# A change to a kernel

A Trainium2 kernel in Tile. Each change is traced through the code before it is run; then its result is given, and at the end why.

## The inputs

From the reference program:

~~~python
D_MODEL = 1024
BATCH = 1
SEQ = 1024
DEPTH = 2
CTX_LEN = 256
GRID_W = 64
CHUNK = 64
EPS = 1e-6
MLSTM_HEAD_DIM = 128
MLSTM_WIDTH = D_MODEL // 2
MLSTM_HEADS = MLSTM_WIDTH // MLSTM_HEAD_DIM
S5_WIDTH = D_MODEL - MLSTM_WIDTH
S5_GROUP = 16
S5_GROUPS = S5_WIDTH // S5_GROUP
S5_STATE = 64
GDN_HEAD_DIM = 128
GDN_WIDTH = D_MODEL
GDN_HEADS = GDN_WIDTH // GDN_HEAD_DIM
FFN_HIDDEN = ((8 * D_MODEL + 3 * 256 - 1) // (3 * 256)) * 256
EVEN_IN = 4 * MLSTM_WIDTH + 4 * MLSTM_HEADS + S5_WIDTH
ODD_IN = 4 * GDN_WIDTH + 4 * GDN_HEADS
kernel_name = "hybrid_mlstm_s5_gdn_prefix_dit"
~~~

The reference program's inputs, by name, type and shape:

~~~text
x: float32 [1, 1024, 1024]
c: float32 [1, 1024]
ctx: float32 [1, 256, 1024]
c_ctx: float32 [1024]
ada_w: float32 [2, 1024, 6144]
ada_b: float32 [2, 6144]
norm1_w: float32 [2, 1024]
norm2_w: float32 [2, 1024]
ffn_w1: float32 [2, 1024, 2816]
ffn_w3: float32 [2, 1024, 2816]
ffn_w2: float32 [2, 2816, 1024]
final_norm_w: float32 [1024]
ev_w_in: float32 [1, 1024, 2576]
ev_i_bias: float32 [1, 2, 4]
ev_f_bias: float32 [1, 2, 4]
ev_head_norm_w: float32 [1, 512]
ev_lam_re: float32 [1, 2, 32, 64]
ev_lam_im: float32 [1, 2, 32, 64]
ev_log_dt: float32 [1, 2, 32]
ev_b_re: float32 [1, 2, 32, 64, 16]
ev_b_im: float32 [1, 2, 32, 64, 16]
ev_c_re: float32 [1, 2, 32, 16, 64]
ev_c_im: float32 [1, 2, 32, 16, 64]
ev_d: float32 [1, 512]
ev_w_glu: float32 [1, 512, 1024]
ev_w_out: float32 [1, 1024, 1024]
od_w_in: float32 [1, 1024, 4128]
od_conv_w: float32 [1, 3, 3, 1, 3072]
od_a_log: float32 [1, 2, 8]
od_dt_bias: float32 [1, 2, 8]
od_head_norm_w: float32 [1, 1024]
od_w_out: float32 [1, 1024, 1024]
~~~

## The kernel

This version passes the check below. Parts that the changes do not touch are left out, as marked.

~~~python
from contextlib import ExitStack
import concourse.bass as bass
import concourse.tile as tile
from concourse import mybir
F32 = mybir.dt.float32
F32R = mybir.dt.float32r
BF16 = mybir.dt.bfloat16
I32 = mybir.dt.int32
AF = mybir.ActivationFunctionType
ALU = mybir.AluOpType
AX = mybir.AxisListType
PSUM = bass.MemoryType.PSUM
DRAM = bass.MemoryType.DRAM
P = 128
D = 1024
KB = D // P
NCTX = 256
NLAT = 1024
T = NCTX + NLAT
NCH = T // P
CHUNKS = [(0, 256), (256, 512), (768, 512)]
EPS = 1e-6
BIG = -1.0e30
# ... lines 24 to 29 stand in the diff
        self.tc = tc
        self.nc = tc.nc
        self.ins = ins
        self.out = out
        self.dumps = dumps or {}
        self.stop = stop
# ... lines 36 to 38 left out
    def pool(self, name, bufs=1, space=None, st=None, other=False):
        if other:
            self.tc.swap_default_side()
            try:
                return self.pool(name, bufs, space, st)
            finally:
                self.tc.swap_default_side()
        kw = {} if space is None else {"space": space}
        if space is not DRAM:
            kw["reuse_waits"] = "tile"
        return (st or self.ctx).enter_context(self.tc.tile_pool(name=name, bufs=bufs, **kw))
    def tri(self, out, fill_keep, fill_else, base, chan, step, op):
        nc = self.nc
        nc.gpsimd.memset(out, fill_keep)
        nc.gpsimd.affine_select(out=out, in_=out, pattern=[[step, out.shape[-1]]], compare_op=op,
                                fill=fill_else, base=base, channel_multiplier=chan)
    def constants(self):
        nc, c = self.nc, self.const
        self.ident = c.tile([P, P], F32, name="ident")
# ... lines 58 to 68 left out
        for _ in range(iters):
# ... lines 70 to 72 left out
    def load_w(self, w, r0, kb, c0, n=P, scale=None, pool=None):
        nc = self.nc
        raw = self.wraw.tile([P, KB * P], F32, name="w_raw")[:, :kb * n].rearrange("p (k n) -> p k n", n=n)
# ... lines 76 to 86 left out
    def mm3(self, ps, lhs, rhs, first, last):
        (lh, ll), (rh, rl) = lhs, rhs
        mm = self.nc.tensor.matmul
        mm(ps, lh, rh, start=first, stop=False)
        mm(ps, lh, rl, start=False, stop=False)
        mm(ps, ll, rh, start=False, stop=last)
    def dense(self, w, rhs, kb, n, c0=0, order=None, mid=0):
# ... lines 94 to 99 left out
    def cond_prepare(self):
        nc, ins = self.nc, self.ins
        with self.tc.tile_pool(name="cp", bufs=1) as cp:
# ... lines 103 to 121 left out
            nr = cp.tile([64, P], F32, name="n_rows")
# ... lines 123 to 136 left out
        for _ in self.cond_steps(i, m):
# ... lines 138 to 152 left out
        pt = self.psm.tile([P, 512], F32, name="a_pt", tag="pm")
# ... lines 154 to 157 left out
        bias = self.adab[:, i, m * 8:(m + 1) * 8].rearrange("p (j h) -> p j h", h=2).unsqueeze(3)
# ... lines 159 to 168 left out
    def norm_rstd(self, ssum_cols, n, scale=1.0 / D):
        nc = self.nc
        v = self.small.tile([P, 16], F32, name="nv")
        nc.vector.tensor_scalar(out=v[:, :n], in0=ssum_cols, scalar1=scale, scalar2=EPS, op0=ALU.mult, op1=ALU.add)
        y = self.small.tile([P, 16], F32, name="ny")
        self.rsqrt(y[:, :n], v[:, :n], self.small, [P, n])
        return y[:, :n]
# ... lines 176 to 189 left out
        sq = self.ntmp.tile([P, 512], F32, name="ntmp")[:, :n]
# ... lines 191 to 204 left out
    def norm_part(self, i, s, ci, o, n, hs, rstd=None):
# ... lines 206 to 231 left out
        for _ in range(n):
# ... lines 233 to 235 left out
        for _ in self.side:
# ... lines 237 to 240 left out
        return self.tc.manual_schedule(engines={e.PE, e.Activation, e.DVE, e.Pool})
# ... lines 242 to 258 left out
        for ci, (t0, n) in enumerate(CHUNKS):
# ... lines 260 to 276 left out
    FWD = list(range(NCH))
    BWD = [1, 0] + list(range(NCH - 1, 1, -1))
    def even_consts(self):
# ... lines 280 to 287 left out
        self.identb = c.tile([P, P], BF16, name="identb")
        nc.vector.tensor_copy(self.identb, self.ident)
        self.maskb = []
        for r in range(2):
            f = self.small.tile([P, P], F32, name="mk_f")
            nc.gpsimd.memset(f, 0.0)
            nc.gpsimd.affine_select(out=f, in_=f, pattern=[[1 - 2 * r, P]], compare_op=ALU.is_ge,
                                    fill=BIG, base=0, channel_multiplier=2 * r - 1)
# ... lines 296 to 298 left out
    def onehot(self, out, row):
        nc = self.nc
        nc.gpsimd.memset(out, 0.0)
        nc.gpsimd.affine_select(out=out, in_=out, pattern=[[0, out.shape[-1]]], compare_op=ALU.not_equal,
                                fill=1.0, base=-row, channel_multiplier=1)
# ... lines 304 to 313 left out
    def mlstm_gates(self, hs, gk):
        nc, ins = self.nc, self.ins
        tmp = ExitStack()
        gp = self.pool("mgt", 1, st=tmp)
        w_in = ins["ev_w_in"][0]
        raw = gp.tile([P, KB, 16], F32, name="wg_raw")
# ... lines 320 to 329 left out
        bias = gp.tile([P, 1], F32, name="g_bias")
# ... lines 331 to 335 left out
        for ci, (t0, n) in enumerate(CHUNKS):
# ... lines 337 to 339 left out
        for c0 in range(0, NCH, 4):
# ... lines 341 to 362 left out
        bcol = gk.tile(S, F32, name="g_b")
# ... lines 364 to 378 left out
        for c0 in range(0, NCH, 4):
            k = min(4, NCH - c0)
            pt = self.psm.tile([P, 512], F32, name="g_pt", tag="pm")
            for c in range(k):
                nc.tensor.transpose(pt[:64, c * P:(c + 1) * P], bp[:, c0 + c].rearrange("p r x -> p (r x)"), self.ident)
            nc.scalar.copy(out=brow[:, c0 * P:(c0 + k) * P], in_=pt[:64, :k * P])
        d0 = gp.tile([64, NCH, P], F32, name="g_d0")
# ... lines 386 to 389 left out
        nc.vector.tensor_copy(d0[32:64, 2:9, P - 1], ftr[32:64, 3:10])
        d0f = d0.rearrange("p c t -> p (c t)")
        mrow = gp.tile([64, T], F32, name="g_mrow")
        sc = nc.vector.tensor_tensor_scan
        sc(out=mrow[0:32], data0=d0f[0:32], data1=brow[0:32], initial=0.0, op0=ALU.add, op1=ALU.max)
        cr = slice(NCTX - 1, None, -1)
# ... lines 396 to 405 stand in the diff
            pt = self.psm.tile([P, 512], F32, name="g_pt", tag="pm")
            for c in range(k):
                nc.tensor.transpose(pt[:, c * 64:(c + 1) * 64], mrow[:, (c0 + c) * P:(c0 + c + 1) * P], self.ident[:64, :64])
            for r in range(2):
                nc.vector.tensor_copy(mt[:, r, c0:c0 + k], pt[:, :k * 64].rearrange("p (c r x) -> p c r x", r=2, x=32)[:, :, r, 0:4])
        psm = self.psm.tile([P, 512], F32, name="g_psm", tag="pm")
        eh = gp.tile([P, 2, P], F32, name="g_eh")
        self.onehot(eh[:, 0], P - 1)
        self.onehot(eh[:, 1], 0)
        for r in range(2):
            nc.tensor.matmul(psm[:, 40 * r:40 * r + 40], eh[:, r], mt[:, r].rearrange("p c h -> p (c h)"), start=True, stop=True)
        ml = gp.tile(S, F32, name="g_ml")
        nc.vector.tensor_copy(ml.rearrange("p r c h -> p (r c h)"), psm[:, :80])
        mo = gp.tile(S, F32, name="g_mo")
        nc.vector.tensor_tensor(out=mo, in0=ml, in1=Ft, op=ALU.add)
        mi = gp.tile(S, F32, name="g_mi")
        for r in range(2):
            self.shift_chunks(mi[:, r], mo[:, r], r)
        ex = gk.tile([P, 4, 2, NCH, 4], F32, name="g_ex")
        nc.vector.tensor_tensor(out=ex[:, 0], in0=mi, in1=mt, op=ALU.subtract)
        nc.vector.scalar_tensor_tensor(out=ex[:, 1].rearrange("p r c h -> p (r c h)"), in0=F.rearrange("p r c h -> p (r c h)"),
                                       scalar=-1.0, in1=mt.rearrange("p r c h -> p (r c h)"), op0=ALU.mult, op1=ALU.subtract)
        nc.vector.tensor_tensor(out=ex[:, 2], in0=bcol, in1=ml, op=ALU.subtract)
        nc.vector.tensor_tensor(out=ex[:, 3], in0=mi, in1=ml, op=ALU.subtract)
# ... lines 430 to 448 stand in the diff
        for c0, k in ((0, 4), (6, 4), (4, 2)):
            pt = self.psd.tile([P, 512], F32, name="k_pt", tag="pd")
            for c in range(k):
                nc.tensor.transpose(pt[:, c * P:(c + 1) * P], kT[:, (c0 + c) * P:(c0 + c + 1) * P], self.ident)
            for r in range(2):
                nc.vector.tensor_tensor(out=kd[r][:, c0:c0 + k], in0=pt[:, :k * P].rearrange("p (c d) -> p c d", d=P),
                                        in1=self.g_kw[:, r, c0:c0 + k, h:h + 1].to_broadcast([P, k, P]), op=ALU.mult)
            pv = self.psd.tile([P, 512], F32, name="v_pt", tag="pd")
            for c in range(k):
                nc.tensor.transpose(pv[:, c * P:(c + 1) * P], vT[:, (c0 + c) * P:(c0 + c + 1) * P], self.ident)
            nc.scalar.copy(out=vx[:, c0:c0 + k, 0:P], in_=pv[:, :k * P].rearrange("p (c d) -> p c d", d=P))
            yield
        cs = t["cs"] = [dp.tile([P, NCH, 130], F32, name=f"cs{r}") for r in range(2)]
        for i in range(NCH - 1):
            for r, order in enumerate((self.FWD, self.BWD)):
                c, nx = order[i], order[i + 1]
                pc = self.psd.tile([P, 512], F32, name="c_ps", tag="pd")
                nc.tensor.matmul(pc[:, :129], kd[r][:, c], vx[:, c, 0:129], start=True, stop=True)
                if i == 0:
                    nc.vector.tensor_copy(cs[r][:, nx, 0:129], pc[:, :129])
                else:
                    nc.vector.scalar_tensor_tensor(out=cs[r][:, nx, 0:129], in0=cs[r][:, c, 0:129],
# ... lines 471 to 563 stand in the diff
        self.s5k = k = self.pool("s5q", 1, st=st, other=True)
        with ExitStack() as s1:
            p = self.pool("s5p", 1, st=s1, other=True)
            rows = p.tile([96, P], F32, name="s5_rows")
            ld = p.tile([32, 2], F32, name="s5_ld")
# ... lines 569 to 571 left out
            nc.vector.tensor_copy(rows[64:96].rearrange("p (j n) -> p j n", j=2), ld.unsqueeze(2).to_broadcast([32, 2, 64]))
            pt = self.psm.tile([P, 512], F32, name="s5_pt", tag="pm")
            nc.tensor.transpose(pt[:, :96], rows, self.ident[:96, :96])
# ... lines 575 to 586 left out
            def ts(o, a_, s1_, s2_, o0, o1):
# ... lines 588 to 612 left out
            cs, sn, cq, sq = new("cos"), new("sin"), new("cq"), new("sq")
# ... lines 614 to 655 left out
            den, nr, cr, cim, t1 = new("den"), new("nr"), new("cr"), new("ci"), new("t1")
# ... lines 657 to 695 left out
    def s5_in_matrices(self, st):
# ... lines 697 to 699 left out
        for r in range(2):
            for a0 in range(0, 16, 4):
# ... lines 702 to 704 left out
                ts = slice(0, 8) if r == 0 else slice(7, None, -1)
# ... lines 706 to 721 left out
    def s5_out_matrices(self):
# ... lines 723 to 725 left out
        with ExitStack() as s1:
# ... lines 727 to 735 left out
            for q in range(4):
                for r in range(2):
                    ett = lambda o, a, b, op: nc.vector.tensor_tensor(out=o, in0=a, in1=b, op=op)
                    aa = slice(r * 16 + q * 4, r * 16 + q * 4 + 4)
                    sh = [P, 4, 9, 16]
                    tc_ = slice(0, 9) if r == 0 else slice(8, None, -1)
                    pc_ = lambda t: t[:, tc_, aa].rearrange("p t a -> p a t").unsqueeze(3).to_broadcast(sh)
                    cv = lambda ri: ct[:, ri, r, q * 4:q * 4 + 4].unsqueeze(2).to_broadcast(sh)
                    wc = p.tile([P, 4, 2, 144], F32, name="s5_wc", bufs=2)
                    x1 = p.tile(sh, F32, name="s5_xc", bufs=2)
                    for ri, (b0, b1) in enumerate(((pr, npi), (npi, pr))):
                        o = wc[:, :, ri].rearrange("p a (t q) -> p a t q", q=16)
                        ett(x1, pc_(b0), cv(0), ALU.mult)
# ... lines 749 to 759 stand in the diff
                        for ri in range(2):
                            nc.tensor.matmul(pk[32 * a4:32 * a4 + 32, :P], bz[:, ri, r * 16 + q * 4 + a4].rearrange("p j q -> p (j q)"),
                                             wc[:, a4, ri, k0:k0 + P], start=(ri == 0), stop=(ri == 1), tile_position=(0, 32 * a4))
                    if r == 0:
                        V.tensor_copy(kt[:, q, 112:240], pk[:, :P])
# ... lines 765 to 769 left out
            tv = self.tt_dr.rearrange("(b g) p s x -> (g p) b s x", b=4)
            for i in range(8):
                nc.sync.dma_start(out=tv[:, :, i], in_=kt[:, :, 16 * i:16 * i + P])
    def s5_inputs(self, hs, mp):
        nc = self.nc
        w_in = self.ins["ev_w_in"][0]
        self.u_dr = self.dr.tile([512, 8, self.C5], F32, name="u_dr")
        for ub in range(4):
            w = self.load_w(w_in, 0, KB, 2064 + ub * P)
            for ci, (t0, n) in enumerate(CHUNKS):
                ps = self.dense(w, lambda k: (hs[ci][0][:, k], hs[ci][1][:, k]), KB, n)
                ut = mp.tile([P, 512], F32, name="mp_t")[:, :n].rearrange("p (s c) -> p s c", s=8)
                nc.scalar.copy(out=ut[:, ::-1], in_=ps.rearrange("p (c s) -> p s c", s=8))
                nc.sync.dma_start(out=self.u_dr[ub * P:(ub + 1) * P, :, t0 // 8:(t0 + n) // 8], in_=ut)
    def s5_u(self, pool, a0, n):
        u = pool.tile([P, n, self.C5], F32, name="s5_uu")
        self.nc.sync.dma_start(out=u, in_=self.u_dr[32 * a0:32 * a0 + 16 * n].rearrange("(g p) s c -> (p s) g c", p=16))
        return u
    def s5_states(self, st):
        nc, C = self.nc, self.C5
        sp = self.pool("s5s", 1, st=st, other=True)
        bst = self.bst = sp.tile([P, 2, 16, 2, 162], F32, name="bst")
        nc.gpsimd.memset(bst[:, :, :, 0, 0:1], 0.0)
        nc.gpsimd.memset(bst[:, :, :, 1, 32:33], 0.0)
        s5l = ExitStack()
        ld = self.pool("s5l", 2, st=s5l)
        for a in range(16):
            if a % 4 == 0:
                u4 = self.s5_u(ld, a, 8)
            u = u4[:, 2 * (a % 4):2 * (a % 4) + 2]
            wb = ld.tile([P, 2, 2, P], F32, name="s5_wb")
            nc.sync.dma_start(out=wb, in_=self.wb_dr[a])
            for r in range(2):
                ps = self.psm.tile([P, 512], F32, name="s5_ps", tag="pm")
                for ri in range(2):
                    for j in range(2):
                        nc.tensor.matmul(ps[64 * j:64 * j + 64, ri * C:(ri + 1) * C], wb[:, r, ri, 64 * j:64 * j + 64], u[:, j],
                                         start=True, stop=True)
                src = ps[:, :2 * C].rearrange("p (i c) -> p i c", i=2)
                if r == 0:
                    nc.scalar.copy(out=bst[:, :, a, 0, 1:1 + C], in_=src)
                else:
                    nc.scalar.copy(out=bst[:, :, a, 1, 0:32], in_=src[:, :, 0:32])
                    nc.scalar.copy(out=bst[:, :, a, 1, 33:33 + C - 32], in_=src[:, :, 32:C])
        s5l.close()
        sl = lambda f, b, rev=False: bass.AP(bst.tensor, bst.offset + f + (16 * 2 * 162 if rev else 0),
                                             [bst.ap[0], [-16 * 2 * 162 if rev else 16 * 2 * 162, 2], [324, 16], [162 + b - f, 2]])
        fslot = lambda i: i + 1
        bslot = lambda i: 31 - i if i < 32 else 160 - (i - 32)
        tp = self.pool("s5t", 2, st=st, other=True)
        for i in range(1, C):
            f0, b0, f1, b1 = fslot(i - 1), bslot(i - 1), fslot(i), bslot(i)
            t1 = tp.tile([P, 2, 16, 2], F32, name="s5_t1")
            t2 = tp.tile([P, 2, 16, 2], F32, name="s5_t2")
            nc.vector.tensor_tensor(out=t1, in0=self.a_re, in1=sl(f0, b0), op=ALU.mult)
            nc.vector.tensor_tensor(out=t2, in0=self.a_im, in1=sl(f0, b0, True), op=ALU.mult)
# ... lines 826 to 869 stand in the diff
        self.cond_unit(0, 0)
        self.cond_unit(0, 1)
        hs = []
        nc = self.nc
        for ci, (t0, n) in enumerate(CHUNKS):
            rstd = self.norm_rstd(self.ssq[:, t0 // P:(t0 + n) // P], n // P)
            hs.append(self.acts(ci))
            for _ in self.norm_part(0, 0, ci, 0, n, hs[ci], rstd):
                pass
            nc.sync.dma_start(out=self.x_dr[:, :, t0:t0 + n].rearrange("k p t -> p k t"), in_=self.x[ci])
        return hs
    def mlstm_project(self, hs, mp, cond):
        nc = self.nc
        w_in = self.ins["ev_w_in"][0]
        self.p_dr = self.dr.tile([16, P, T], F32, name="p_dr")
        for h in range(4):
            for i, (f, sc) in ((1, (AF.Copy, 128.0 ** -0.5)), (2, (AF.Copy, 1.0)), (0, (AF.Copy, 1.0)), (3, (AF.Tanh, 0.5))):
                w = self.load_w(w_in, 0, KB, i * 512 + h * P)
                for ci, (t0, n) in enumerate(CHUNKS):
                    ps = self.dense(w, lambda k: (hs[ci][0][:, k], hs[ci][1][:, k]), KB, n)
                    t = mp.tile([P, 512], F32, name="mp_t")[:, :n]
                    nc.scalar.activation(out=t, in_=ps, func=f, scale=sc)
                    nc.sync.dma_start(out=self.p_dr[4 * h + i, :, t0:t0 + n], in_=t)
                for _ in range(2):
                    next(cond, None)
    def s5_glu(self, st):
        nc, C = self.nc, self.C5
        wg = self.ins["ev_w_glu"][0]
        gp = self.pool("glu", 1, st=st)
# ... lines 899 to 910 stand in the diff
            wb = self.load_w(wg, 0, 4, 512 + m * P)
            bo = gq.tile([P, C, 8], F32, name="glu_o")
            for s0, ns in ((0, 3), (3, 3), (6, 2)):
                sl = slice(s0 * C, (s0 + ns) * C)
                rhs = lambda k: (yh[:, k, sl], yl[:, k, sl])
                pg = self.dense(wb, rhs, 4, ns * C)
                th = gq.tile([P, 3 * C], F32, name="glu_t")
                nc.scalar.activation(out=th[:, :ns * C], in_=pg, func=AF.Tanh, scale=0.5)
                pa = self.dense(wa, rhs, 4, ns * C)
                nc.vector.scalar_tensor_tensor(out=bo[:, :, s0:s0 + ns].rearrange("p c s -> p s c"), in0=th[:, :ns * C].rearrange("p (s c) -> p s c", c=C),
                                               scalar=1.0, in1=pa.rearrange("p (s c) -> p s c", c=C), op0=ALU.add, op1=ALU.mult)
                yield
            nc.sync.dma_start(out=self.ydr[4 + m], in_=bo.rearrange("p c s -> p (c s)"))
    def out_proj(self, i, w_out, chunks, st, scale, first, after):
# ... lines 925 to 928 left out
        for ci in chunks:
            t0, n = CHUNKS[ci]
            yh, yl = ys[ci] = self.acts(ci)
            for k in self.late:
                raw = oq.tile([P, 512], F32, name="y_raw")
# ... lines 934 to 941 left out
        for ci in chunks:
            t0, n = CHUNKS[ci]
# ... lines 944 to 967 left out
    def ffn(self, i, chunks, hs, w0, st, cond, unit, after):
        nc, ins = self.nc, self.ins
        w2 = ins["ffn_w2"][i]
        G = 2 if i == 0 else 3
        nt = sum(CHUNKS[ci][1] for ci in chunks)
        gp = self.pool("fg", G + 1, st=st)
        nb = FFN // P
        nw = 8 // G
        wp = self.pool("fw", KB // nw - 2, st=st) if G > 2 else None
        gates = {}
        def up(m, w, mid=0):
            gh = gp.tile([P, nt], F32R, name="g_hi")
            gl = gp.tile([P, nt], F32R, name="g_lo")
            for ci in chunks:
                t0, n = CHUNKS[ci][0] - T + nt, CHUNKS[ci][1]
# ... lines 983 to 995 left out
        def down_block(ms, w, d, c0, ci, o, n):
            t0 = CHUNKS[ci][0] - T + nt + o
# ... lines 998 to 1035 left out
    def layer0(self):
        self.x_dr = self.dr.tile([KB, P, T], F32, name="x_dr")
        self.ydr = self.dr.tile([KB, P, T], F32, name="ydr")
        so = ExitStack()
# ... lines 1040 to 1042 left out
        with ExitStack() as s0:
# ... lines 1044 to 1052 left out
            mp = self.pool("mp", 3, st=s0)
            with ExitStack() as s1:
# ... lines 1055 to 1057 left out
            self.s5_out_matrices()
            sk.close()
            self.s5_states(s5)
            self.araw = self.pool("araw", 2, st=s0)
            self.mlstm_project(hs, mp, self.cond_many([(0, m) for m in range(2, 6)]))
        with ExitStack() as s0:
# ... lines 1064 to 1084 stand in the diff
        self.xp = self.pool("xp", 1, st=xst, other=True)
        self.nacc = self.pool("nacc", 3, st=xst, other=True)
        self.ntmp = self.pool("ntmp", 4, st=xst, other=True)
        self.sums = {}
        self.late = late
        hs, hn = {}, {}
# ... lines 1091 to 1094 left out
        self.order = ExitStack()
        with ExitStack() as s0:
# ... lines 1097 to 1102 left out
    def layer1_norm(self, ci, o, n, hs):
# ... lines 1104 to 1106 left out
        if ci > 0:
            t0 = CHUNKS[ci][0] + o
            self.nc.sync.dma_start(out=self.x_dr[:, :, t0:t0 + n].rearrange("k p t -> p k t"), in_=self.x[ci][:, :, o:o + n])
    LCH = 8
    def odd_consts(self, c):
# ... lines 1112 to 1115 left out
        with ExitStack() as s1:
# ... lines 1117 to 1119 left out
            for b in range(3):
                nc.gpsimd.affine_select(out=f, in_=f, pattern=[[-1, 20], [0, P]], compare_op=ALU.not_equal,
                                        fill=1.0, base=-32 * b, channel_multiplier=1)
            nc.vector.tensor_copy(self.sel3, f)
        m = {}
        def tri(name, parts):
            f = c.tile([P, P], F32, name="m_f", bufs=2)
            nc.gpsimd.memset(f, 1.0)
            for p0, p1, up in parts:
                s = 1 if up else -1
                nc.gpsimd.affine_select(out=f[p0:p1], in_=f[p0:p1], pattern=[[s, P]], compare_op=ALU.is_ge,
                                        fill=0.0, base=-s * p0, channel_multiplier=-s)
# ... lines 1132 to 1136 left out
        parts = [(0, 64, True), (64, P, False)]
# ... lines 1138 to 1153 left out
        V.reciprocal(out=a, in_=a)
# ... lines 1155 to 1164 left out
    def gdn_gates(self, hs, gk):
        nc, ins = self.nc, self.ins
        tmp = ExitStack()
        gp = self.pool("dgt", 1, st=tmp, other=True)
        w_in = ins["od_w_in"][0]
        raw = gp.tile([P, KB, 32], F32, name="dg_raw")
# ... lines 1171 to 1180 left out
        bias = gp.tile([P, 1], F32, name="dg_bias")
# ... lines 1182 to 1185 left out
        for ci, (t0, n) in enumerate(CHUNKS):
# ... lines 1187 to 1190 left out
        for c0 in range(0, NCH, 4):
# ... lines 1192 to 1266 left out
        wc = lambda i: self.wcv[:, blk, i:i + 1]
# ... lines 1268 to 1280 left out
        for t0 in range(0, off + NLAT, 512):
# ... lines 1282 to 1288 left out
        for c0 in range(0, nch, 4):
# ... lines 1290 to 1313 left out
        kT = tp.tile([P, T], F32, name="d_fT", bufs=3)
        self.conv_block(hs, D + h * P, 8 + h, kT, True, qp)
        self.nc.sync.dma_start(out=self.k_dr[h], in_=kT)
        qT = tp.tile([P, NLAT], F32, name="d_qT", bufs=2)
        self.conv_block(hs, h * P, h, qT, False, qp)
        self.gdn_gate(hs, h, qp)
        vT = tp.tile([P, T], F32, name="d_fT", bufs=3)
# ... lines 1321 to 1325 left out
        kT, qT, vT = kqv
# ... lines 1327 to 1330 left out
        for _ in range(Y1):
# ... lines 1332 to 1352 left out
        for _ in range(Y2):
# ... lines 1354 to 1366 left out
        for _ in range(Y3):
            yield
        for c0 in (2, 6):
# ... lines 1370 to 1378 left out
        for _ in range(Y4):
            yield
        for c0, k in ((0, 2), (2, 4), (6, 4)):
# ... lines 1382 to 1465 left out
        for nm, n, src in (("kT", T, self.k_dr[h]), ("vt", T, self.v_dr[h].rearrange("p c d -> p (c d)")), ("kt", T, self.kt_dr[h].rearrange("p c d -> p (c d)")),
                           ("q0", NLAT, self.q_dr[h, 0]), ("q1", NLAT, self.q_dr[h, 1]), ("at0", NLAT, self.at_dr[h, 0].rearrange("p c t -> p (c t)")),
                           ("at1", NLAT, self.at_dr[h, 1].rearrange("p c t -> p (c t)"))):
# ... lines 1469 to 1471 left out
    def gdn_inverse(self, h, t, dp, sp):
        nc = self.nc
        Y = t["Y"] = [dp.tile([P, NCH, P], F32, name=f"e_Y{r}") for r in range(2)]
        flat = lambda a: a.rearrange("p c t -> p (c t)")
        new = lambda nm, k: sp.tile([P, 4, P], F32, name=nm)[:, :k]
        for c0, k in ((0, 2), (6, 4), (2, 4)):
# ... lines 1478 to 1508 left out
        kT, Y = t["kT"], t["Y"]
# ... lines 1510 to 1518 left out
        banks = lambda nm: [self.psm.tile([P, 512], F32, name=nm, tag="pm")[:, :P] for r in range(2)]
# ... lines 1520 to 1541 left out
                ps, Sn = banks("e_ps"), tiles("e_S")
# ... lines 1543 to 1567 left out
        for c0 in (4, 0):
# ... lines 1569 to 1586 left out
        def drive(main, fill):
            while True:
                with self.tc.high_priority(offset=600):
                    if next(main, self_end) is self_end:
                        break
                for f in fill:
                    next(f, None)
            for f in fill:
                for _ in f:
                    pass
# ... lines 1597 to 1599 left out
        for _ in self.gdn_inverse(0, t, dp, sp):
# ... lines 1601 to 1610 left out
        for _ in last[0]:
            pass
    def layer1(self):
        nc, dr = self.nc, self.dr
# ... lines 1615 to 1683 left out
        rstd = self.norm_rstd(self.norm_sums((ci, o), n), n // P)
# ... lines 1685 to 1718 left out
~~~

## The check

Each version is built for the chip and then run in the instruction-level simulator with its race detector on. The run must end, and the outputs must be finite and agree with the reference within bounds. A version can fail by a data race, a semaphore race, a deadlock, NaN or inf, wrong values, a read of memory that it has not written, or a refusal by the build. The simulator fills memory that was never written with NaN and refuses most reads of bytes that still belong to an earlier tile. Tile gives a tile its slot at its first write; tiles of one tag take their slots in the order in which the code first writes them, while other ready work may be reordered; a deadlock over slots is found when the kernel is built. The race detector takes semaphore waits and drains, with what follows from them, as order. Queue order serves between TensorE's matmuls and transposes, except in the row-tile case below; on another engine it does not order a compute instruction's write after an earlier compute instruction's read, whatever the distance. It also counts as data races, when nothing orders them, two engines on one PSUM bank and 32-partition quadrant, reads included; two matmuls from different row tiles of one tiling mode into one bank and quadrant; and two Pool instructions in which different Q7 cores both read or both write the same 16 partitions, the cores being counted from each operand's start partition. A wait on an engine's compute instruction covers its earlier compute instructions. Most reads of SBUF or PSUM bytes last written under another tensor's name are refused, padding included.

## Change 1, to the kernel above

~~~diff
--- before.py
+++ after.py
@@ -24,6 +24,7 @@
 FFN = 2816
 HP = 400
 Y1, Y2, Y3, Y4, Y5 = 3, 4, 3, 1, 2
+N1, N2, N3 = 85, 30, 60
 self_end = object()
 class Kernel:
     def __init__(self, tc, ins, out, dumps=None, stop=None):
@@ -396,10 +397,16 @@
         sc(out=mrow[32:64, cr], data0=d0f[32:64, cr], data1=brow[32:64, cr], initial=0.0, op0=ALU.add, op1=ALU.max)
         lr = slice(T - 1, NCTX - 1, -1)
         sc(out=mrow[32:64, lr], data0=d0f[32:64, lr], data1=brow[32:64, lr], initial=mrow[32:64, 0:1], op0=ALU.add, op1=ALU.max)
-        nm = gk.tile([P, T], F32, name="g_nm")
-        nc.vector.memset(nm[64:128], 0.0)
-        nc.vector.tensor_scalar(out=nm[0:64], in0=mrow, scalar1=-1.0, scalar2=None, op0=ALU.mult)
-        self.negm = nm
+        n1 = gk.tile([P, T], BF16, name="g_n1")
+        n2 = gk.tile([64, T], BF16, name="g_n2")
+        nr = gp.tile([64, T], F32, name="g_nr")
+        nd = gp.tile([64, T], BF16, name="g_nd")
+        nc.vector.tensor_scalar(out=n1[0:64], in0=mrow, scalar1=-1.0, scalar2=None, op0=ALU.mult)
+        nc.vector.scalar_tensor_tensor(out=nr, in0=mrow, scalar=-1.0, in1=n1[0:64], op0=ALU.mult, op1=ALU.subtract)
+        nc.vector.tensor_copy(nd, nr)
+        nc.vector.tensor_tensor(out=n2, in0=nr, in1=nd, op=ALU.subtract)
+        nc.sync.dma_start(out=n1[64:128], in_=nd)
+        self.negm = n1, n2
         mt = gp.tile(S, F32, name="g_mt")
         for c0 in range(0, NCH, 8):
             k = min(8, NCH - c0)
@@ -430,19 +437,27 @@
         nc.scalar.activation(out=ex, in_=ex, func=AF.Exp)
         self.g_b = bcol
         self.g_ainter, self.g_em, self.g_kw, self.g_alpha = (ex[:, i] for i in range(4))
-        self.sel = gk.tile([P, 8, P], F32, name="g_sel")
+        self.sel = gk.tile([P, 8, P], BF16, name="g_sel")
         for r in range(2):
             for h in range(4):
-                self.onehot(self.sel[:, r * 4 + h], 32 * r + h)
+                f = gp.tile([P, P], F32, name="g_self", bufs=2)
+                nc.gpsimd.memset(f, 0.0)
+                for b in range(2):
+                    nc.gpsimd.affine_select(out=f, in_=f, pattern=[[0, P]], compare_op=ALU.not_equal, fill=1.0,
+                                            base=-(64 * b + 32 * r + h), channel_multiplier=1)
+                nc.gpsimd.tensor_copy(self.sel[:, r * 4 + h], f)
         tmp.close()
+    GROUPS = [(h, c0, k) for h in range(4) for c0, k in ((4, 4), (0, 4), (8, 2))]
+    def mlstm_load(self, h, t, dp, wp):
+        nc = self.nc
+        for nm, i, p in (("vT", 2, wp), ("kT", 1, dp), ("qT", 0, dp)):
+            t[nm] = p.tile([P, T], F32, name=nm)
+            nc.sync.dma_start(out=t[nm], in_=self.p_dr[4 * h + i])
+        t["so"] = dp.tile([P, T], F32, name="so")
+        nc.sync.dma_start(out=t["so"], in_=self.p_dr[4 * h + 3])
     def mlstm_states(self, h, t, dp, wp):
         nc = self.nc
-        for nm, i in (("kT", 1), ("qT", 0)):
-            t[nm] = dp.tile([P, T], F32, name=nm)
-            nc.sync.dma_start(out=t[nm], in_=self.p_dr[4 * h + i])
-        vT = wp.tile([P, T], F32, name="vT")
-        nc.sync.dma_start(out=vT, in_=self.p_dr[4 * h + 2])
-        kT = t["kT"]
+        kT, vT = t["kT"], t["vT"]
         vx = t["vx"] = dp.tile([P, NCH, 130], F32, name="vx")
         nc.gpsimd.memset(vx[:, :, 128:130], 1.0)
         kd = [wp.tile([P, NCH, P], F32, name=f"kd{r}") for r in range(2)]
@@ -471,93 +486,126 @@
                                                    scalar=self.g_alpha[:, r, c, h:h + 1], in1=pc[:, :129],
                                                    op0=ALU.mult, op1=ALU.add)
             yield
-    def mlstm_outputs(self, h, t, wp, sp):
-        nc = self.nc
-        kT, qT, vx, cs = t["kT"], t["qT"], t["vx"], t["cs"]
-        so = wp.tile([P, T], F32, name="so")
-        nc.sync.dma_start(out=so, in_=self.p_dr[4 * h + 3])
-        for c0, k in ((4, 4), (8, 2), (0, 4)):
-            pst = self.psm.tile([P, 512], F32, name="s_ps", tag="pm")
+    def mlstm_weights(self, g, t, u, sp):
+        nc = self.nc
+        h, c0, k = g
+        pst = self.psm.tile([P, 512], F32, name="s_ps", tag="pm")
+        for c in range(k):
+            sl = slice((c0 + c) * P, (c0 + c + 1) * P)
+            nc.tensor.matmul(pst[:, c * P:(c + 1) * P], t["kT"][:, sl], t["qT"][:, sl], start=True, stop=True)
+        sst = sp.tile([P, 512], F32, name="sst")
+        nc.scalar.copy(out=sst[:, :k * P], in_=pst[:, :k * P])
+        yield
+        u["e"] = []
+        sl = slice(c0 * P, (c0 + k) * P)
+        for r in range(2):
+            pe = self.psm.tile([P, 512], F32, name="e_ps", tag="pm")
+            sel = self.sel[:, r * 4 + h]
+            nc.tensor.matmul(pe[:, :k * P], sel, self.negm[0][:, sl], start=True, stop=False)
+            nc.tensor.matmul(pe[:, :k * P], sel[0:64], self.negm[1][:, sl], start=False, stop=False)
+            nc.tensor.matmul(pe[:, :k * P], self.identb, self.maskb[r][:, :k].rearrange("p c t -> p (c t)"), start=False, stop=True)
+            e = sp.tile([P, 512], F32, name=f"e_sb{r}")
             for c in range(k):
-                sl = slice((c0 + c) * P, (c0 + c + 1) * P)
-                nc.tensor.matmul(pst[:, c * P:(c + 1) * P], kT[:, sl], qT[:, sl], start=True, stop=True)
-            sst = sp.tile([P, 512], F32, name="sst")
-            nc.scalar.copy(out=sst[:, :k * P], in_=pst[:, :k * P])
-            hsum = sp.tile([P, 4, P], F32, name="hsum")[:, :k]
-            es = []
-            for r in range(2):
-                pe = self.psm.tile([P, 512], F32, name="e_ps", tag="pm")
-                nc.tensor.matmul(pe[:, :k * P], self.sel[:, r * 4 + h], self.negm[:, c0 * P:(c0 + k) * P], start=True, stop=False)
-                nc.tensor.matmul(pe[:, :k * P], self.identb, self.maskb[r][:, :k].rearrange("p c t -> p (c t)"), start=False, stop=True)
-                e = sp.tile([P, 512], F32, name=f"e_sb{r}")
-                for c in range(k):
-                    nc.scalar.activation(out=e[:, c * P:(c + 1) * P], in_=pe[:, c * P:(c + 1) * P], func=AF.Exp,
-                                         bias=self.g_b[:, r, c0 + c, h:h + 1])
-                nc.gpsimd.tensor_tensor(out=e[:, :k * P], in0=e[:, :k * P], in1=sst[:, :k * P], op=ALU.mult)
-                es.append(e)
+                nc.scalar.activation(out=e[:, c * P:(c + 1) * P], in_=pe[:, c * P:(c + 1) * P], func=AF.Exp,
+                                     bias=self.g_b[:, r, c0 + c, h:h + 1])
+            nc.gpsimd.tensor_tensor(out=e[:, :k * P], in0=e[:, :k * P], in1=sst[:, :k * P], op=ALU.mult)
+            u["e"].append(e)
+            yield
+    def mlstm_heads(self, g, t, u, sp):
+        nc = self.nc
+        h, c0, k = g
+        qT, vx, cs = t["qT"], t["vx"], t["cs"]
+        hsum = u["h"] = sp.tile([P, 4, P], F32, name="hsum")[:, :k]
+        zs = [sp.tile([P, 4, 130], F32, name=f"z{r}") for r in range(2)]
+        for r in range(2):
+            z = zs[r]
+            for c in range(k):
+                cc = c0 + c
+                pz = self.psm.tile([P, 512], F32, name="z_ps", tag="pm")
+                inter = cc != (0, 1)[r]
+                if inter:
+                    nc.tensor.matmul(pz[:, 256:385], qT[:, cc * P:(cc + 1) * P], cs[r][:, cc, 0:129], start=True, stop=True)
+                nc.tensor.matmul(pz[:, :129], u["e"][r][:, c * P:(c + 1) * P], vx[:, cc, 0:129], start=True, stop=True)
+                nc.scalar.copy(out=z[:, c, 0:129], in_=pz[:, :129])
+                if inter:
+                    nc.vector.scalar_tensor_tensor(out=z[:, c, 0:129], in0=pz[:, 256:385],
+                                                   scalar=self.g_ainter[:, r, cc, h:h + 1], in1=z[:, c, 0:129],
+                                                   op0=ALU.mult, op1=ALU.add)
+                if c % 2 == 1:
+                    yield
+            den = sp.tile([P, 4], F32, name="den")[:, :k]
+            dz = z[:, :k, 128]
+            nc.vector.scalar_tensor_tensor(out=den, in0=dz, scalar=-1.0, in1=dz, op0=ALU.mult, op1=ALU.max)
+            nc.vector.tensor_tensor(out=den, in0=den, in1=self.g_em[:, r, c0:c0 + k, h], op=ALU.max)
+            nc.vector.reciprocal(out=den, in_=den)
+            zz = z[:, :k, 0:P]
+            nc.gpsimd.tensor_tensor(out=hsum if r == 0 else zz, in0=zz, in1=den.unsqueeze(2).to_broadcast([P, k, P]), op=ALU.mult)
+            if r == 1:
+                nc.gpsimd.tensor_tensor(out=hsum, in0=hsum, in1=zz, op=ALU.add)
+        ss = sp.tile([P, 4], F32, name="hss")[:, :k]
+        sq = sp.tile([P, P], F32, name="hsq")
+        for c in range(k):
+            nc.scalar.activation(out=sq, in_=hsum[:, c], func=AF.Square, accum_out=ss[:, c:c + 1])
+        rstd = self.norm_rstd(ss, k, 1.0 / P)
+        nc.vector.tensor_tensor(out=hsum, in0=hsum, in1=rstd.unsqueeze(2).to_broadcast([P, k, P]), op=ALU.mult)
+        yield
+    def mlstm_finish(self, g, t, u):
+        nc = self.nc
+        h, c0, k = g
+        pt = self.psm.tile([P, 512], F32, name="y_pt", tag="pm")
+        for c in range(k):
+            nc.tensor.transpose(pt[:, c * P:(c + 1) * P], u["h"][:, c], self.ident)
+        sl = slice(c0 * P, (c0 + k) * P)
+        so = t["so"]
+        nc.vector.scalar_tensor_tensor(out=so[:, sl], in0=so[:, sl], scalar=1.0, in1=pt[:, :k * P], op0=ALU.add, op1=ALU.mult)
+        nc.sync.dma_start(out=self.ydr[h, :, sl], in_=so[:, sl])
+        yield
+    def mlstm_outputs(self, dp, wp, sp):
+        ts = [{} for _ in range(4)]
+        us = [{} for _ in self.GROUPS]
+        states = iter(())
+        self.mlstm_load(0, ts[0], dp, wp)
+        yield from self.mlstm_states(0, ts[0], dp, wp)
+        n = len(self.GROUPS)
+        for i in range(n + 2):
+            parts = []
+            if 0 < i <= n:
+                g = self.GROUPS[i - 1]
+                parts.append((self.mlstm_heads(g, ts[g[0]], us[i - 1], sp), g[2] + 1))
+            if i < n:
+                g = self.GROUPS[i]
+                parts.append((self.mlstm_weights(g, ts[g[0]], us[i], sp), 3))
+                if i % 3 and g[0] < 3:
+                    parts.append((self.take(states, 6), 6))
+            yield from self.merge(parts)
+            if i > 1:
+                g = self.GROUPS[i - 2]
+                yield from self.mlstm_finish(g, ts[g[0]], us[i - 2])
+            if i < n and i % 3 == 0 and g[0] < 4:
+                h = self.GROUPS[i][0] + 1
+                if h < 4:
+                    self.mlstm_load(h, ts[h], dp, wp)
+                    states = self.mlstm_states(h, ts[h], dp, wp)
+    @staticmethod
+    def take(gen, n):
+        for _ in range(n):
+            if next(gen, self_end) is self_end:
+                return
+            yield
+    @staticmethod
+    def merge(streams):
+        turns = sorted(((j + 0.5) / n, i) for i, (_, n) in enumerate(streams) for j in range(n))
+        for _, i in turns:
+            if next(streams[i][0], self_end) is not self_end:
                 yield
-            zs = [sp.tile([P, 4, 130], F32, name=f"z{r}") for r in range(2)]
-            for r in range(2):
-                z = zs[r]
-                for c in range(k):
-                    cc = c0 + c
-                    pz = self.psm.tile([P, 512], F32, name="z_ps", tag="pm")
-                    inter = cc != (0, 1)[r]
-                    if inter:
-                        nc.tensor.matmul(pz[:, 256:385], qT[:, cc * P:(cc + 1) * P], cs[r][:, cc, 0:129], start=True, stop=True)
-                    nc.tensor.matmul(pz[:, :129], es[r][:, c * P:(c + 1) * P], vx[:, cc, 0:129], start=True, stop=True)
-                    nc.scalar.copy(out=z[:, c, 0:129], in_=pz[:, :129])
-                    if inter:
-                        nc.vector.scalar_tensor_tensor(out=z[:, c, 0:129], in0=pz[:, 256:385],
-                                                       scalar=self.g_ainter[:, r, cc, h:h + 1], in1=z[:, c, 0:129],
-                                                       op0=ALU.mult, op1=ALU.add)
-                    if c % 2 == 1:
-                        yield
-                den = sp.tile([P, 4], F32, name="den")[:, :k]
-                dz = z[:, :k, 128]
-                nc.vector.scalar_tensor_tensor(out=den, in0=dz, scalar=-1.0, in1=dz, op0=ALU.mult, op1=ALU.max)
-                nc.vector.tensor_tensor(out=den, in0=den, in1=self.g_em[:, r, c0:c0 + k, h], op=ALU.max)
-                nc.vector.reciprocal(out=den, in_=den)
-                zz = z[:, :k, 0:P]
-                nc.gpsimd.tensor_tensor(out=hsum if r == 0 else zz, in0=zz, in1=den.unsqueeze(2).to_broadcast([P, k, P]), op=ALU.mult)
-                if r == 1:
-                    nc.gpsimd.tensor_tensor(out=hsum, in0=hsum, in1=zz, op=ALU.add)
-            yield
-            ss = sp.tile([P, 4], F32, name="hss")[:, :k]
-            sq = sp.tile([P, P], F32, name="hsq")
-            for c in range(k):
-                nc.scalar.activation(out=sq, in_=hsum[:, c], func=AF.Square, accum_out=ss[:, c:c + 1])
-            rstd = self.norm_rstd(ss, k, 1.0 / P)
-            nc.vector.tensor_tensor(out=hsum, in0=hsum, in1=rstd.unsqueeze(2).to_broadcast([P, k, P]), op=ALU.mult)
-            yield
-            pt = self.psm.tile([P, 512], F32, name="y_pt", tag="pm")
-            for c in range(k):
-                nc.tensor.transpose(pt[:, c * P:(c + 1) * P], hsum[:, c], self.ident)
-            sl = slice(c0 * P, (c0 + k) * P)
-            nc.vector.scalar_tensor_tensor(out=so[:, sl], in0=so[:, sl], scalar=1.0, in1=pt[:, :k * P], op0=ALU.add, op1=ALU.mult)
-            yield
-        nc.sync.dma_start(out=self.ydr[h], in_=so)
-    @staticmethod
-    def drive(streams, fill=()):
-        streams = list(streams)
-        while streams:
-            for g in list(streams) + list(fill):
-                for _ in range(g[1]):
-                    if next(g[0], self_end) is self_end:
-                        if g in streams:
-                            streams.remove(g)
-                        break
-    @staticmethod
-    def slow(gen, n):
-        for _ in gen:
-            for _ in range(n):
-                yield
+        for g, _ in streams:
+            yield from g
     L5 = 8
     C5 = T // 8
     def s5_poles(self, keep, st):
         nc, ins = self.nc, self.ins
         self.wb_dr = self.dr.tile([16, P, 2, 2, P], F32, name="wb_dr")
-        self.wc_dr = self.dr.tile([16, P, 2, 2, P], F32, name="wc_dr")
+        self.wc_dr = self.dr.tile([2, 32, 64, 2, P], F32, name="wc_dr")
         self.tt_dr = self.dr.tile([32, 16, 8, P], F32, name="tt_dr")
         self.a_re = keep.tile([P, 2, 16, 2], F32, name="s5_ar")
         self.a_im = keep.tile([P, 2, 16, 2], F32, name="s5_ai")
@@ -749,11 +797,9 @@
                         ett(o, pc_(b1), cv(1), ALU.mult)
                         ett(o, x1, o, ALU.add if ri == 0 else ALU.subtract)
                     k1 = 16 if r == 0 else 0
-                    wo = p.tile([P, 4, 2, P], F32, name="s5_wo")
                     for ri in range(2):
-                        nc.scalar.copy(out=wo[:, :, ri].rearrange("p a (q t) -> p a t q", t=8),
-                                       in_=wc[:, :, ri, k1:k1 + P].rearrange("p a (t q) -> p a t q", q=16))
-                    nc.sync.dma_start(out=self.wc_dr[q * 4:q * 4 + 4, :, r].rearrange("a p i n -> p a i n"), in_=wo)
+                        nc.sync.dma_start(out=self.wc_dr[ri, q * 8:q * 8 + 8, :, r].rearrange("(a j) n x -> (j n) a x", j=2),
+                                          in_=wc[:, :, ri, k1:k1 + P])
                     pk = self.psm.tile([P, 512], F32, name="s5_pk", tag="pm")
                     for a4 in range(4):
                         k0 = 0 if r == 0 else 16
@@ -826,44 +872,43 @@
             nc.vector.tensor_tensor(out=t1, in0=t1, in1=t2, op=ALU.add)
             nc.vector.tensor_tensor(out=sl(f1, b1), in0=t1, in1=sl(f1, b1), op=ALU.add)
         nc.vector.tensor_copy(bst[:, :, :, 1, 161:162], bst[:, :, :, 1, 0:1])
+        sw = self.dr.tile([64, 16 * 2 * 162], F32, name="sw_dr")
+        a, b = (x.rearrange("p a r c -> p (a r c)") for x in (bst[64:128, 0], bst[0:64, 1]))
+        nc.sync.dma_start(out=sw, in_=a)
+        nc.sync.dma_start(out=a, in_=b)
+        nc.sync.dma_start(out=b, in_=sw)
     def s5_outputs(self, st):
         nc, C, bst = self.nc, self.C5, self.bst
-        self.y_dr = self.dr.tile([32, 16, 8, C], F32, name="y5_dr")
-        zp = self.pool("s5z", 1, st=st, other=True)
+        self.y_dr = self.dr.tile([8, 32, 16, C], F32, name="y5_dr")
         zl = self.pool("s5y", 2, st=st, other=True)
-        wz = [zp.tile([P, 2, 2, 2, P], F32, name=f"s5_wz{i}") for i in range(2)]
-        for w in wz:
-            nc.gpsimd.memset(w, 0.0)
         for a in range(16):
             if a % 2 == 0:
                 u4 = self.s5_u(zl, a, 4)
-                t0 = zl.tile([P, 4, P], F32, name="s5_t0")
-                nc.sync.dma_start(out=t0, in_=self.tt_dr[2 * a:2 * a + 4].rearrange("g p s x -> (p s) g x"))
                 t4 = zl.tile([P, 4, P], F32, name="s5_t4")
-                nc.gpsimd.tensor_copy(t4.rearrange("p g (q t) -> p g t q", t=8), t0.rearrange("p g (t q) -> p g t q", q=16))
-            u, tz = (x[:, 2 * (a % 2):2 * (a % 2) + 2] for x in (u4, t4))
-            w = wz[a % 2]
-            for j in range(2):
-                nc.sync.dma_start(out=w[64 * j:64 * j + 64, j], in_=self.wc_dr[a, 64 * j:64 * j + 64])
+                nc.sync.dma_start(out=t4, in_=self.tt_dr[2 * a:2 * a + 4].rearrange("g p s x -> (p s) g x"))
+                w4 = zl.tile([P, 2, 2, 2, P], F32, name="s5_w4")
+                for ri in range(2):
+                    nc.sync.dma_start(out=w4[64 * ri:64 * ri + 64].rearrange("p a j r x -> p (a j) (r x)"),
+                                      in_=self.wc_dr[ri, 2 * a:2 * a + 4].rearrange("g n r x -> n g (r x)"))
             ps = self.psd.tile([P, 512], F32, name="s5_py", tag="pd")
             for j in range(2):
                 o = ps[:, j * C:(j + 1) * C]
                 mm = nc.tensor.matmul
-                mm(o, tz[:, j], u[:, j], start=True, stop=False)
-                for ri in range(2):
-                    mm(o, w[:, j, 0, ri], bst[:, ri, a, 0, 0:C], start=False, stop=False)
-                for ri in range(2):
-                    mm(o[:, 0:32], w[:, j, 1, ri], bst[:, ri, a, 1, 1:33], start=False, stop=False)
-                    mm(o[:, 32:C], w[:, j, 1, ri], bst[:, ri, a, 1, 34:162], start=False, stop=(ri == 1))
+                w = w4[:, a % 2, j]
+                mm(o, t4[:, 2 * (a % 2) + j], u4[:, 2 * (a % 2) + j], start=True, stop=False)
+                mm(o, w[:, 0], bst[:, j, a, 0, 0:C], start=False, stop=False)
+                mm(o[:, 0:32], w[:, 1], bst[:, j, a, 1, 1:33], start=False, stop=False)
+                mm(o[:, 32:C], w[:, 1], bst[:, j, a, 1, 34:162], start=False, stop=True)
             n = 2 * C
             y = ps[:, :n]
-            g1 = zp.tile([P, 2 * C], F32, name="s5_g1", bufs=2)
+            g1 = zl.tile([P, 2 * C], F32, name="s5_g1")
             nc.scalar.activation(out=g1, in_=y, func=AF.Square)
             nc.vector.tensor_scalar(out=g1, in0=g1, scalar1=0.044715, scalar2=1.0, op0=ALU.mult, op1=ALU.add)
             nc.vector.tensor_tensor(out=g1, in0=g1, in1=y, op=ALU.mult)
             nc.scalar.activation(out=g1, in_=g1, func=AF.Tanh, scale=0.7978845608028654)
             nc.vector.scalar_tensor_tensor(out=g1, in0=g1, scalar=1.0, in1=y, op0=ALU.add, op1=ALU.mult)
-            nc.sync.dma_start(out=self.y_dr[2 * a:2 * a + 2].rearrange("j q t c -> (q t) j c"), in_=g1.rearrange("p (j c) -> p j c", j=2))
+            for j in range(2):
+                nc.sync.dma_start(out=self.y_dr[:, 2 * a + j], in_=g1[:, j * C:(j + 1) * C])
             yield
     def entry(self):
         self.load_x()
@@ -899,12 +944,12 @@
         gq = self.pool("gluq", 2, st=st)
         yh = gp.tile([P, 4, 8 * C], F32R, name="glu_h")
         yl = gp.tile([P, 4, 8 * C], F32R, name="glu_l")
-        for k in range(4):
-            for t in (slice(0, 4 * C), slice(4 * C, 8 * C)):
-                raw = gq.tile([P, 4 * C], F32, name="glu_raw")
-                nc.sync.dma_start(out=raw, in_=self.y_dr[8 * k:8 * k + 8].rearrange("g q t c -> (g q) (t c)")[:, t])
-                nc.scalar.activation(out=yh[:, k, t], in_=raw, func=AF.Copy, scale=0.5)
-                nc.vector.scalar_tensor_tensor(out=yl[:, k, t], in0=raw, scalar=0.5, in1=yh[:, k, t].bitcast(F32), op0=ALU.mult, op1=ALU.subtract)
+        for t in range(8):
+            raw = gq.tile([P, 4, C], F32, name="glu_raw")
+            nc.sync.dma_start(out=raw, in_=self.y_dr[t].rearrange("(k g) q c -> (g q) k c", k=4))
+            o = slice(t * C, (t + 1) * C)
+            nc.scalar.activation(out=yh[:, :, o], in_=raw, func=AF.Copy, scale=0.5)
+            nc.vector.scalar_tensor_tensor(out=yl[:, :, o], in0=raw, scalar=0.5, in1=yh[:, :, o].bitcast(F32), op0=ALU.mult, op1=ALU.subtract)
             yield
         for m in range(4):
             wa = self.load_w(wg, 0, 4, m * P, scale=0.5)
@@ -1064,21 +1109,22 @@
             dp = self.pool("mh2", 2, st=s0)
             wp = self.pool("mh", 1, st=s0)
             sp = self.pool("mhs", 2, st=s0)
+            heads = self.mlstm_outputs(dp, wp, sp)
             s5out = self.s5_outputs(s5)
-            ts = [{} for _ in range(4)]
-            self.drive([(self.mlstm_states(0, ts[0], dp, wp), 1), (s5out, 1)])
+            self.order = ExitStack()
+            self.order.enter_context(self.tc.manual_schedule(engines={mybir.EngineType.PE}))
+            for _ in self.take(heads, N1):
+                pass
+            for _ in self.merge([(self.take(heads, N2), N2), (s5out, 16)]):
+                pass
             s5.close()
-            glu = self.slow(self.s5_glu(s0), 3)
-            for h in range(4):
-                st = [(self.mlstm_outputs(h, ts[h], wp, sp), 2)]
-                if h < 3:
-                    st.append((self.mlstm_states(h + 1, ts[h + 1], dp, wp), 1))
-                self.drive(st, [(glu, 1)] if h > 0 else [])
-            self.drive([(glu, 1)])
+            for _ in self.merge([(heads, N3), (self.s5_glu(s0), 16)]):
+                pass
+            self.order.close()
         so.close()
         self.hst = ExitStack()
         self.hs = self.out_ffn(0, self.ins["ev_w_out"][0], (0, 1, 2), lambda k: self.hnw[:, k:k + 1] if k < 4 else None,
-                               (0, 1, 2, 4, 5, 6, 7, 3), [(1, m) for m in range(6)], self.layer1_norm)
+                               (0, 1, 2, 3, 4, 5, 6, 7), [(1, m) for m in range(6)], self.layer1_norm)
     def out_ffn(self, i, w_out, chunks, scale, late, cond, after):
         self.hy = self.pool("hy", 1, st=self.hst)
         xst = self.xst = ExitStack()
~~~

### Trace

**Step 1. The hunks in order.**
- Constants: `N1, N2, N3 = 85, 30, 60`.
- Gates: `g_nm` becomes bf16 `g_n1` [128,T] and `g_n2` [64,T], with `g_nr`, `g_nd` in `gp`. A DMA fills `n1[64:128]`.
- `self.sel` becomes bf16, built through `g_self`.
- mLSTM: `mlstm_load` is split off, and `so` moves from `wp` to `dp`. Outputs become weights, heads and finish, pipelined over 12 groups.
- `wc_dr` becomes [2,32,64,2,P], written directly from `wc`; `s5_wo` goes.
- After the scan, `bst` halves are exchanged through DRAM `sw_dr`.
- `s5_outputs`: `y_dr` becomes [8,32,16,C], `w4` replaces the zero-padded `wz`, and each group gets one K=128 product per direction.
- `s5_glu`: `raw` is read per `t`.
- `layer0`: new interleaving under PE manual schedule; the `late` order changes.

**Step 2. Is the three-way bf16 split exact enough, and is every row written?**
`n1[0:64]` takes bf16(-m). `nr` is -m minus that. `nd` is bf16 of `nr`, and `n2` is the rest in bf16. Three 8-bit pieces cover an fp32 mantissa. `nc.sync.dma_start(out=n1[64:128], in_=nd)` is bf16 to bf16, so it does not cast and suits the sync queue. All 128 rows of `n1` have writers, and so do the 64 rows of `n2`.

The selector for r=1, h=2 has base -34 for b=0 and -98 for b=1, so ones stand at rows 34 and 98 and both pieces are summed. `sel[0:64]` against `negm[1]` sees only row 34 and adds the third piece. Both operands start at partition 0. The three products form one group, with `start=True` first only. This closes on values.

**Step 3. Does the mLSTM pipeline lock on slots?**
`dp` has two slots per tag. `load(1)` comes at the end of i=0. `load(2)` comes at the end of i=3, where `so` of head 0 is still needed by `mlstm_finish` of group 2 in i=4. The new `so` load must therefore wait, but the work before that finish does not need head 2's `so`: `heads` of group 3, `weights` of group 4 and `states(2)` use `kT`, `qT`, `vT`, `vx`, `cs`. Head 0's `kT` and `qT` were last used by weights(2) in i=2 and heads(2) in i=3. Only the PE is held to written order, so the later store on the sync queue may be placed before the waiting load.

`hsum` has two slots: at i, group i-1 takes one while group i-2 keeps the other until its finish. The `e_sb` tags have the same depth. `states(h+1)` yields 3+9=12 times, and `take(states, 6)` at i%3 of 1 and 2 gives 12, so it is done before weights at the next i%3=0. No cycle appears. At i=0 `g` is set by `g = self.GROUPS[i]` before `g[0] < 4` is read.

**Step 4. Does the new `wc_dr` layout match its reader?**
The write goes to `wc_dr[ri, 8q:8q+8, :, r]` viewed as "(j n) a x". The j stride is 64·256=16384 elements and the n stride 256, so the two merge. The shape is [128,4,128] on both sides. Partition 64j+n of pair a lands in group 2a+j, row n. The reader puts groups 2a..2a+3 for `ri` on `w4[64*ri:64*ri+64]`, shape [64,4,256] on both sides. For even a, `w4[:, a % 2, j]` therefore has the real rows below and the imaginary rows above. Columns stay in (t q) order, as in `tt_dr`. The layout holds.

**Step 5. Does the output side match?**
The partition of `ps` is t·16+q. `y_dr[:, 2 * a + j]` has shape [8,16,160], and the source is [128,160]. Element order agrees, and the SBUF side walks partitions by dim 0. The shapes differ in rank; whether the builder minds is not shown, and the Trainium skill does not say. The glu read `y_dr[t]` as "(k g) q c -> (g q) k c" gives [128,4,160], and partition g·16+q is the row that the old code used.

**Step 6. Does the exchange give the operand that `w4` expects?**
`a` is `bst[64:128, 0]` (real, j=1) and `b` is `bst[0:64, 1]` (imaginary, j=0). The DMAs go a to `sw`, b to a, `sw` to b. Afterwards `bst[:, j]` holds real states of group j on partitions 0-63 and imaginary ones on 64-127. This matches `w4`. Each DMA conflicts with the one before it, so Tile places completion waits, which the Trainium skill's DMA page says are what orders DMAs.

**Step 7. Has every byte read by the exchange been written?**
The view `rearrange("p a r c -> p (a r c)")` takes all 16·2·162=5184 elements per partition, so every slot 0..161 of both directions.

Writers for direction 1:
- `bst[:, :, :, 1, 0:32]`;
- the memset of 32:33;
- 33:33+C-32, that is 33..160;
- 161 by the last `tensor_copy`.

That direction is complete.

Writers for direction 0:
- the memset `bst[:, :, :, 0, 0:1]`;
- `bst[:, :, a, 0, 1:1 + C]` with C=160, that is 1..160.

The scan's writes go through `sl(f1, b1)` with `fslot(i) = i + 1`, at most 160 for i=159. For the first trip, f1=2 and b1=30. For the last, f1=160 and b1=160-127=33, so the offset between directions is 162-127=35 and it stays in direction 1. Nothing writes direction 0, slot 161. All of `s5_states` is printed, so no omitted line can write it.

The earlier readers avoided that slot: `bst[:, ri, a, 0, 0:C]` stops at 159, and direction 1 alone reads 34:162. The first new DMA, `nc.sync.dma_start(out=sw, in_=a)`, reads slot 161 of direction 0 for each of 16 values of a, on partitions 64..127. The second DMA reads the same gap in `b`.

**Step 8. What lies in that gap?**
`sp` is the pool "s5s" on the other side. "s5p" was opened and closed on that side earlier, so the bytes probably belong to an old tile, which the simulator refuses to read. If never written, they are NaN, in a slot where no matmul reads them. Either way the DMA reads bytes that `bst` never wrote.

**Step 9. Remaining places.**
`s5_outputs` drops the `wz` memsets, and `w4` is filled completely: two halves of 64 partitions. The final `late` order reads `ydr` blocks, all of which are written before `so.close()`. In the mLSTM and S5 output pools space moves little: `so` adds 5120 B, while the S5 side loses 4096 B. The total cannot be formed.

**Step 10. Weighing.**
The certain fault is the exchange reading padding slot 161 of direction 0, which no instruction writes on any schedule. It precedes `s5_outputs`. The rank mismatch of step 5 is only a possible build refusal. The forecast is a refused read of unwritten or foreign bytes, at the first `sw` DMA.

Verdict before the run: it reads memory that it has not written, or goes out of bounds (chance of passing: 8 in 100).

### Result

The version read memory that it had not written, or went out of bounds.

~~~text
RuntimeError: Attempt to read data for sbuf tensor bst_1888 (id: 266) accessed memory that's potentially conflicting with
  - s5_ang_184 (line 627, 
~~~

## Trying a fix

Step 7 found this fault, and step 8 its form: the refused tensor `bst_1888` (id 266) is `bst`; `s5_ang_184` is the older tile conflicting with it, and line 627 belongs to that tile. The message is cut there. Direction 0's slot 161 needs a writer before the exchange.

~~~diff
--- before.py
+++ after.py
@@ -838,4 +838,5 @@
         nc.gpsimd.memset(bst[:, :, :, 0, 0:1], 0.0)
         nc.gpsimd.memset(bst[:, :, :, 1, 32:33], 0.0)
+        nc.gpsimd.memset(bst[:, :, :, 0, 161:162], 0.0)
         s5l = ExitStack()
         ld = self.pool("s5l", 2, st=s5l)
~~~

The memset covers slot 161 of direction 0 for both planes and all 16 pairs on 128 partitions, so both exchanged halves are fully written. It adds no tile and no space, starts at partition 0 like the other Pool memsets, and no matmul reads the slot. The message came from simulated execution, so the build had likely accepted the layouts and slots. The remaining risk is a race or wrong values later, in the new outputs. Chance of passing: 85 in 100.

The patched version passed the check.

The run confirms that defining slot 161 of direction 0 ends the refusal, and that the rest of the change passes with it. The patch cures the read, though the zeros serve only the whole-row copy, since no matmul uses that slot. It keeps the whole change and costs one more Pool memset per run of `s5_states`. No run tested the other hunks alone, and the patched version was not run on a chip.

## Why change 1 failed

The rule, that most reads of bytes of an earlier tile are refused, is the check's, and the message applies it. Before the change the gap was there too, but direction 0 was read only through `sl(...)` and `bst[:, ri, a, 0, 0:C]`. On a chip (not run) the stale bytes would only travel between slots that no matmul reads, so by the code only the checker objects.

The trace in hindsight. Step 7 decided it, by listing the writers of both directions against the full row; step 8 rightly allowed for an old tile's bytes. Step 7's "Nothing writes direction 0, slot 161" and step 10's "which no instruction writes on any schedule" are false as worded: `out=a` and `out=b` of the exchange cover that slot, but after the reads. These counts hold on recounting: 12 yields of `mlstm_states`, base -98, offset 35, 5120 B and 4096 B. Step 10's naming of the first `sw` DMA goes beyond the message, which names no instruction. The patched version keeps the `y_dr` store of different rank, so step 5's open doubt is settled: the builder accepts it. Step 8's pool for the old tile was a guess; the message gives no pool.

To carry over. When a change adds a copy of whole rows of a tile that was read only in slices before, list the writers of each row slot that come before the copy, padding included, because a gap that no earlier reader touched becomes a read of bytes that were never written or that still belong to an earlier tile.
